# Two-layer conditioned network: state-space and convolution mixer, pooling mixer, MLPs

A Trainium2 kernel in Tile, and a series of changes to it. Each change is traced through the code, then its result is given.

The kernel normalises and modulates 512 tokens of width 1024, then runs a bidirectional state-space mixer with a gated convolution branch, followed by MLP and pooling stages. Many matrix products use F32R operands split by `split` into a high part and a remainder, and `mm3` adds three products in a PSUM bank. Phase tables (`ph`, `EB`, `Er`, `Ei`) and power tables (`PG`, `PO`) are built on the Vector engine, with copies on the Scalar engine, and consumed in `NST` = 8 steps of `GQ` = 4 groups. The `ENG` strings select the engine of many elementwise operations, and tagged pools bound the number of live tiles. The order between engines, and the reuse of slots, follows from the tracked reads and writes of each tile.

## The inputs

The reference program's inputs, by name, type and shape:

~~~text
x: float32 [1, 512, 1024]
c: float32 [1, 1024]
ctx: float32 [1, 256, 1024]
c_ctx: float32 [1024]
w_ada: float32 [2, 1024, 6144]
b_ada: float32 [2, 6144]
norm_mix_g: float32 [2, 1024]
norm_mlp_g: float32 [2, 1024]
w_in: float32 [1, 1024, 1536]
w_out: float32 [1, 1024, 1024]
s5_lam_re: float32 [1, 2, 32, 64]
s5_lam_im: float32 [1, 2, 32, 64]
s5_log_step: float32 [1, 2, 32]
s5_b_re: float32 [1, 2, 32, 64, 16]
s5_b_im: float32 [1, 2, 32, 64, 16]
s5_c_re: float32 [1, 2, 32, 16, 64]
s5_c_im: float32 [1, 2, 32, 16, 64]
s5_d: float32 [1, 512]
s5_w_glu: float32 [1, 512, 512]
conv_w: float32 [1, 31, 512]
conv_b: float32 [1, 512]
conv_ln_g: float32 [1, 512]
conv_ln_b: float32 [1, 512]
pool_w: float32 [1, 4, 256, 256]
pool_b: float32 [1, 4, 256]
pool_scale: float32 [1, 1024]
mlp_w1: float32 [2, 1024, 4096]
mlp_w2: float32 [2, 4096, 1024]
final_g: float32 [1024]
~~~

## The kernel

This version passes the check below. Parts that the changes do not touch are left out, as marked.

~~~python
import math
import numpy as np
import concourse.bass as bass
import concourse.tile as tile
from concourse import mybir
F32 = mybir.dt.float32
F32R = mybir.dt.float32r
I32 = mybir.dt.int32
AF = mybir.ActivationFunctionType
OP = mybir.AluOpType
PSUM = bass.MemoryType.PSUM
DRAM = bass.MemoryType.DRAM
D = 1024
L = 512
LC = 256
KT = 8
NG = 32
PH = 16
T = 8
NCH = L // T
NCC = LC // T
NJ = NCH + NCC
FF = 4096
EPS = 1e-6
CONVK = 31
WINS = (2, 4, 8, 16)
NLEV = 7
GQ = 4
NST = NG // GQ
VP = L + 31
X4 = L + 28
SLOT = 544
RING0 = (3, 2, 2)
RING1 = (4, 3, 3)
NTMP = 6
PACE = "000000001201010013323223210322001332222132021330"
ENG = dict(
    wg="VVVV", gl="VVVV", yl="VVVV", ge="S", z="S", ul="VVVVVVVV", ucl="VVVVVVVV", pos="VVVVVVVV", ph="V", bb="V", eb="V",
    g="VVVVVVVVVVVVVVVVVVVVVVVVVVVVVVVVVVVVVVVVVVVVVVVV", e="VVVVVVVVVVVVVVVVVVVVVVVVVVVVVVVVVVVVVVVVVVVVVVVV", o="VVVVVVVVVVVVVVVVVVVVVVVVVVVVVVVVVVVVVVVVVVVVVVVV",
    ra="VVVVVVVVVVVVVVVV", um="VVVVVVVVVVVVVVVVVVVVVVVVVVVVVVVV", ua="VVVVVVVVVVVVVVVVVVVVVVVVVVVVVVVV",
    wv="VVVVVVVV", ln="VVVV", wo="VVVVVVVVVVVVVVVV",
    w="VVVVVVVV", wdb="VVVVVVVV", wub="VVVVVVVV",
    hp="VVVVVVVV", sq="V", tn="VVVVVVVV", nc="V", nl="VVVVVVVV",
    tp="V", pa="VVVVVVVV", pc="VSSVSSVS", pl="VVVVVVVV",
    rq="VSVVVSSS", hc="SSVVVVVS", hl="VVVVVVVV",
)
GLT = "mnsc"
WT = "cc"
YB = 1
AT = "c"
GWT = (("g", "g", "g", "g"), ("cv", "cv", "cv", "GT"))
REV = (1,)
CWH = ("h", "h", "h", "wraw")
WSEQ = ("1A", "0A", "0B", "1B")
NT = "m"
ZS = 1
UT = "smsmsmsm"
GTG = "mm"
KTG = "mn"
KQ = "P"
XQ = "P"
OQ = "P"
FOG = 2
FILL0 = ("v0 a3", "", "")
FILL = ("v1", "", "c0 v2 a2", "c1 c2 v3", "a3 y", "c3", "h k a4 n", "w7 z", "g w9 w9")
NREST = (1, 1, 1, 1, 2, 2, 2, 2)
NB = 16
LB = 5
CORD = ((), (), (), (0, 1), (2, 3, 4), (), (), (5, 6, 7))
SLOTS = dict(e=7, g=4, cv=3)
HALF = (slice(0, L // 2), slice(L // 2, L))
POOLSRC = (slice(0, 264), slice(264, L))
# ... lines 73 to 78 left out
GELU_C = 2.0 * math.sqrt(2.0 / math.pi)
SM = {}
# ... lines 81 to 85 left out
SMW = _o
def body(tc, I, out, dbg=None):
    nc = tc.nc
    V, S, G, PE = nc.vector, nc.scalar, nc.gpsimd, nc.tensor
    dma = nc.sync.dma_start
    def dq(t, i):
        return S.dma_start if t[i % len(t)] == "S" else dma
    def tt(e, o, a, b, op):
        e.tensor_tensor(o, a, b, op=op)
    def mul(e, o, a, b):
        e.tensor_tensor(o, a, b, op=OP.mult)
    def add(e, o, a, b):
        e.tensor_tensor(o, a, b, op=OP.add)
    def sub(e, o, a, b):
        e.tensor_tensor(o, a, b, op=OP.subtract)
    def ts(o, a, s1, op0, s2=None, op1=None):
        if s2 is None:
            V.tensor_scalar(o, a, s1, None, op0=op0)
        else:
            V.tensor_scalar(o, a, s1, s2, op0=op0, op1=op1)
    def stt(o, a, s, b, op0, op1):
        V.scalar_tensor_tensor(o, a, s, b, op0=op0, op1=op1)
    def f(ap):
        return ap.bitcast(F32)
    def E(what, i):
        t = ENG[what]
        return {"V": V, "G": G, "S": S}[t[i % len(t)]]
    def EC(what, i=0):
        return [E(what, 6 * i + k) for k in range(6)]
    def copy(e, o, a):
        if e is S:
            S.activation(o, a, AF.Copy)
        else:
            e.tensor_copy(o, a)
    def split(o_h, o_l, src, eh, el):
        copy(eh, o_h, src)
        sub(el, o_l, src, f(o_h))
    def mm3(ps, wh, wl, xh, xl, first, last):
        PE.matmul(ps, wh, xh, start=first, stop=False)
        PE.matmul(ps, wh, xl, start=False, stop=False)
        PE.matmul(ps, wl, xh, start=False, stop=last)
    with tc.tile_pool(name="persist", bufs=1) as P, tc.tile_pool(name="ps", bufs=1, space=PSUM) as PS:
        nh = P.tile([128, KT, L], F32R, name="nh")
        nl = P.tile([128, KT, L], F32R, name="nl")
        sm = P.tile([128, SMW], F32, name="sm")
        ident = P.tile([128, 128], F32, name="ident")
        ones = P.tile([128, 128], F32, name="ones")
        mod = P.tile([128, 2, 6, KT], F32, name="mod")
        def smv(n):
            o, w = SM[n]
            return sm[:, o:o + w]
        bada = smv("bada").rearrange("p (l m) -> p l m", l=2)
        gv = smv("g").rearrange("p (s m) -> p s m", s=5)
        cv = smv("cv").rearrange("p (s j) -> p s j", s=3)
        def rsqrt_small(ps_ap, m, n, scale):
            x = P.tile([128, 4], F32, name="rs_x", tag="rs_x", bufs=2)[:m, :n]
            y = P.tile([128, 4], F32, name="rs_y", tag="rs_y", bufs=2)[:m, :n]
            ts(x, ps_ap, scale, OP.mult, EPS, OP.add)
            tt(G, y, x, mhalf[:m, :n], OP.pow)
            return y
        def blocks(ntok):
            nj = -(-ntok // 128)
            while ntok % nj:
                nj += 1
            return nj, ntok // nj
        def bcast_rsqrt(sums, ntok, dim, tag="m"):
            nj, m = blocks(ntok)
            ps = bank("ps_ms", tag)
            for j in range(nj):
                for i, sq in enumerate(sums):
                    PE.matmul(ps[:m, j:j + 1], sq[:, j * m:(j + 1) * m], ones[:, 0:1], start=i == 0,
                              stop=i == len(sums) - 1)
            y = rsqrt_small(ps[:m, :nj], m, nj, 1.0 / dim)
            dg = tmp("dg")[:m, 0:ntok]
            mul(V, dg.rearrange("p (a b) -> p a b", a=nj), ident[:m, None, :m].to_broadcast([m, nj, m]),
                y[:, :, None].to_broadcast([m, nj, m]))
            pr = bank("ps_r", tag)
            PE.matmul(pr[:, :ntok], ones[:m], dg, start=True, stop=True)
            return pr[:, :ntok]
        def bank(nm, tag):
            return PS.tile([128, 512], F32, name=nm, tag=tag, bufs=dict(s=4, c=2, m=1, n=1)[tag])
        def tmp(nm, n=512, dt=F32):
            return P.tile([128, 512], dt, name=nm, tag="t", bufs=NTMP)[:, :n]
        def htile(nm, shape):
            return P.tile(shape, F32, name=nm, tag="H", bufs=1)
        dma(sm, I["sm"])
        G.memset(ones, 1.0)
        mhalf = P.tile([128, 4], F32, name="mhalf")
        G.memset(mhalf, -0.5)
        G.memset(ident, 0.0)
        G.affine_select(out=ident, in_=ident, compare_op=OP.not_equal, fill=1.0, base=0,
                        pattern=[[-1, 128]], channel_multiplier=1)
        class Ring:
            def __init__(self, pool, bufs):
                self.pool, self.bufs = pool, bufs
            def raw(self, src, shape):
                w = self.pool.tile([128] + list(shape), F32, name="wraw", tag="wraw", bufs=self.bufs[0])
                dma(w, src)
                return w
            def get(self, src, shape, eh=S, el=V):
                w = self.raw(src, shape)
                wh = self.pool.tile([128] + list(shape), F32R, name="whi", tag="whi", bufs=self.bufs[1])
                wl = self.pool.tile([128] + list(shape), F32R, name="wlo", tag="wlo", bufs=self.bufs[2])
# ... lines 189 to 197 left out
        def load_x(t, src):
            for d0 in range(0, KT, 2):
                dma(t[:, d0:d0 + 2], I[src][:, d0:d0 + 2])
        def add_pos(e, t, d):
            hv = t[:, d].rearrange("p (r c) -> p r c", r=8)
            pe = posr[:, d, :, None] if d < 4 else posc[:, d - 4, None, :]
            add(e, hv, hv, pe.to_broadcast([128, 8, 64]))
        def add_pos_k(e, t, d):
            hv = t[:, d].rearrange("p (k r m) -> p k r m", k=T, r=8)
            if d < 4:
                pe = posr[:, d, None, :, None]
            else:
                pe = posc[:, d - 4].rearrange("p (m k) -> p k m", k=T)[:, :, None, :]
            add(e, hv, hv, pe.to_broadcast([128, T, 8, 8]))
# ... lines 212 to 223 left out
        def norm_scale(h, tk, a, b):
            n = tk.stop - tk.start
            R = bcast_rsqrt(sumsq(h, tk), n, D)
            for d in range(KT):
                t = tmp("tn", n)
                stt(t, h[:, d, tk], a(d), R, OP.mult, OP.mult)
                yield d, t, b(d)
        def split_shift(o_h, o_l, t, b):
            S.activation(o_h, t, AF.Identity, bias=b)
            stt(o_l, t, b, f(o_h), OP.add, OP.subtract)
        def mlp_norm(h, l, tk):
            for d, t, b in norm_scale(h, tk, lambda d: mod[:, l, 4, d:d + 1], lambda d: mod[:, l, 3, d:d + 1]):
                split_shift(nh[:, d, tk], nl[:, d, tk], t, b)
        def out_proj(ring, h, d, parts, tk, tags="sc"):
            n = tk.stop - tk.start
            ps = bank("ps_o", tags[d % 2])[:, :n]
            for part in parts:
                wh, wl = ring.get(I["wout"][d, part], [4, 128], el=E("wo", 2 * d + part))
                for kt in range(4):
                    x = 4 * part + kt
                    mm3(ps, wh[:, kt], wl[:, kt], nh[:, x, tk], nl[:, x, tk],
                        part == parts[0] and kt == 0, part == parts[-1] and kt == 3)
            stt(h[:, d, tk], ps, mod[:, 0, 2, d:d + 1], h[:, d, tk], OP.mult, OP.add)
        def mixer0(P0):
            ring = Ring(P0, RING0)
            PG = P0.tile([128, 2, NG, T], F32, name="PG")
            PO = P0.tile([128, 2, NG, T], F32, name="PO")
            ph = P0.tile([128, 2, NLEV, NG], F32, name="ph")
            R8 = P0.tile([128, NG], F32, name="R8")
            EB = P0.tile([128, 2, NG, NB], F32, name="EB")
            Bb = P0.tile([128, 2, NG, PH], F32, name="Bb")
            Cc = P0.tile([128, 2, NG, PH], F32, name="Cc")
            dsk = P0.tile([PH, NG], F32, name="dsk")
            Dd = P0.tile([PH, NG, PH], F32, name="Dd")
            S2 = P0.tile([128, KT, 32], F32, name="S2")
            sel = P0.tile([128, 32], F32, name="sel")
            def w4(nm, tag, dt=F32, n=512):
                w = SLOT if tag == "cv" else 512
                return P0.tile([128, w], dt, name=nm, tag=tag, bufs=SLOTS[tag])[:, :n]
            lre = P0.tile([128, NG], F32, name="lre")
            lim = P0.tile([128, NG], F32, name="lim")
            lst = P0.tile([128, NG], F32, name="lst")
# ... lines 266 to 269 left out
            ctx = P0.tile([128, KT, LC], F32, name="ctx", tag="A")
            G.memset(S2, 0.0)
            cs = P0.tile([128, 2, KT], F32, name="cs")
# ... lines 273 to 276 left out
            def ada_half(src):
                r = []
                for i in range(2):
                    w = w4("wah", "g")
                    dma(w.rearrange("p (k m) -> p k m", m=128), src[:, 4 * i:4 * i + 4])
                    r += [w[:, k * 128:k * 128 + 128] for k in range(4)]
                return r
            def ada_full(src):
                w = ring.raw(src, [KT, 128])
                return [w[:, k] for k in range(KT)]
            def ada_pe(srcs, ld, tag="n"):
                n = len(srcs)
                ws = [l(src) for l, src in zip(ld, srcs)]
                def go():
# ... lines 291 to 296 left out
                    a = P0.tile([128, 256], F32, name="ada", tag="ada", bufs=1)[:, :n * 128]
# ... lines 298 to 303 left out
            scr = P0.tile([128, NG * 128], F32, name="scr", tag="U")
            used = [0]
            def small(n=NG, dt=F32):
                r = scr[:, used[0]:used[0] + n]
                used[0] += n
                return r.bitcast(dt) if dt is not F32 else r
            sx = P0.tile([128, 2, L], F32, name="sx", tag="ysb")
# ... lines 311 to 322 left out
            def norm_c():
                qs = []
                for d in range(0, KT, 2):
                    q = w4("sq", "cv")
                    S.activation(q.rearrange("p (a b) -> p a b", a=2), ctx[:, d:d + 2], AF.Square)
                    if qs:
                        add(V, qs[0], qs[0], q)
                    qs.append(q)
                add(V, qs[0][:, 0:LC], qs[0][:, 0:LC], qs[0][:, LC:2 * LC])
                copy(S, Rs[1], bcast_rsqrt([qs[0][:, 0:LC]], LC, D))
            Br_, Bi_ = (P0.tile([128, NG * PH], F32, name="Bx", tag="K2", bufs=2) for _ in range(2))
            ux = [bank("ux", "s") for _ in range(4)]
            uc = [bank("uc", "c") for _ in range(2)]
            ab = P0.tile([128, KT, 2, 2], F32, name="ab")
            adas, wus = {}, {}
            def u_load(d):
                adas[d] = ada_pe([I["wada0"][d, 0], I["wada0"][d, 1]], (ada_half, ada_full))
                wus[d] = w4("wu", "e")
                dma(wus[d], I["win_u"][d])
                if d == 0:
                    dma(ctx, I["ctxT"])
                if d == 2:
                    dma(lim, I["lam"][:, 1])
                    dma(Br_, I["B"][:, 0])
                    dma(Bi_, I["B"][:, 1])
                if d == 3:
                    dma(Cc, I["C"])
                    dma(dsk, I["dsk"])
            def u_ada(d):
                p2 = adas[d]()
                bd = bada[:, 0].rearrange("p (m d) -> p m d", d=KT)[:, 0:2, d, None].to_broadcast([128, 2, 2])
                add(V, ab[:, d], p2, bd)
                ts(ab[:, d, 1], ab[:, d, 1], 1.0, OP.add, gv[:, 0, d:d + 1], OP.mult)
            whl = {}
            def u_mod(src, R, n, d, v, oh, ol, el):
                t = tmp("tn", n)
                stt(t, src, ab[:, d, 1, v:v + 1], R, OP.mult, OP.mult)
                split_shift(oh, ol, t, ab[:, d, 0, v:v + 1])
            def u_mm(xh, xl, d, dst):
                wh, wl = whl[d]
                for i, ps in enumerate(dst):
                    ks = slice(128 * i, 128 * i + 128)
                    PE.matmul(ps, xh[:, ks], wh, start=d == 0, stop=False)
                    PE.matmul(ps, xh[:, ks], wl, start=False, stop=False)
                    PE.matmul(ps, xl[:, ks], wh, start=False, stop=d == KT - 1)
            def w_step(d):
                whl[d] = w4("wuh", "e", F32R), w4("wul", "e", F32R)
                split(*whl[d], wus[d], S, V)
            def x_step(d):
                u_mod(x0[:, d], Rs[0], L, d, 0, nh[:, d], nl[:, d], E("ul", d))
                u_mm(nh[:, d], nl[:, d], d, ux)
            def c_step(d):
                c2 = w4("c2", "cv", F32R)
                ch, cl = c2[:, 0:LC], c2[:, LC:2 * LC]
                u_mod(ctx[:, d], Rs[1], LC, d, 1, ch, cl, E("ucl", d))
                u_mm(ch, cl, d, uc)
            def expm(x, n, e_out, em_out):
# ... lines 380 to 392 left out
                if em_out is not None:
                    ts(em_out, s, -1.0, OP.add)
                    mul(V, p, p, s)
                    add(V, em_out, em_out, p)
            def cmul(e, orr, oi, ar, ai, br, bi, t):
                mul(e[0], orr, ar, br)
                mul(e[1], t, ai, bi)
                sub(e[2], orr, orr, t)
                mul(e[3], oi, ar, bi)
                mul(e[4], t, ai, br)
                add(e[5], oi, oi, t)
            dt_, a2, ea, em = small(), small(2 * NG), small(2 * NG), small(2 * NG)
            PW = small(2 * (T + 1) * NG).rearrange("p (r k q) -> p r k q", r=2, q=NG)
            def discretise():
                ts(lre, lre, -1e-4, OP.min)
                expm(lst, NG, dt_, None)
                mul(V, a2[:, 0:NG], lre, dt_)
                ts(a2[:, NG:2 * NG], a2[:, 0:NG], float(T), OP.mult)
                expm(a2, 2 * NG, ea, em)
                V.tensor_copy(R8, ea[:, NG:2 * NG])
                NA = 2 * NG
                ang, mi, mf, z, sn, co, cm1 = (small(NA, dt) for dt in (F32, I32, F32, F32, F32, F32, F32))
                mul(V, ang[:, 0:NG], lim, dt_)
                ts(ang[:, NG:NA], ang[:, 0:NG], float(T), OP.mult)
                ts(mi, ang, 1.0 / (2 * math.pi), OP.mult)
                V.tensor_copy(mf, mi)
                stt(ang, mf, -PI2A, ang, OP.mult, OP.add)
                stt(ang, mf, -PI2B, ang, OP.mult, OP.add)
                stt(ang, mf, -PI2C, ang, OP.mult, OP.add)
                ts(ang, ang, 0.5, OP.mult)
                mul(V, z, ang, ang)
                ts(sn, z, 1.0 / math.factorial(13), OP.mult)
                for i in (11, 9, 7, 5, 3):
                    stt(sn, sn, (-1.0) ** ((i - 1) // 2) / math.factorial(i), z, OP.add, OP.mult)
                stt(sn, sn, 1.0, ang, OP.add, OP.mult)
                ts(co, z, 1.0 / math.factorial(12), OP.mult)
                for i in (10, 8, 6, 4, 2):
                    stt(co, co, (-1.0) ** (i // 2) / math.factorial(i), z, OP.add, OP.mult)
                ts(co, co, 1.0, OP.add)
                stt(ph[:, 1, 0:2].rearrange("p a b -> p (a b)"), sn, 2.0, co, OP.mult, OP.mult)
                stt(cm1, sn, -2.0, sn, OP.mult, OP.mult)
                ts(ph[:, 0, 0:2].rearrange("p a b -> p (a b)"), cm1, 1.0, OP.add)
                tph = small(2 * NG).rearrange("p (a b) -> p a b", a=2)
                for lv in range(2, LB + 2):
                    cmul(EC("ph"), ph[:, 0, lv], ph[:, 1, lv], ph[:, 0, lv - 1], ph[:, 1, lv - 1], ph[:, 0, lv - 1],
                         ph[:, 1, lv - 1], tph[:, 0])
                for ri, x in enumerate((co, sn)):
                    copy(S, EB[:, ri, :, 0], x[:, NG:NA])
                lmr, lmi = small(), PW[:, 1, 1]
                G.memset(PW[:, 0, 0], 1.0)
                G.memset(PW[:, 1, 0], 0.0)
                mul(V, lmr, em[:, 0:NG], ph[:, 0, 0])
                add(V, lmr, lmr, cm1[:, 0:NG])
                mul(V, lmi, ea[:, 0:NG], ph[:, 1, 0])
                mul(V, PW[:, 0, 1], ea[:, 0:NG], ph[:, 0, 0])
                n = 1
                tpw = small(4 * NG)
                while n < T:
                    pr, pi = (PW[:, x, n][:, None, :].to_broadcast([128, n, NG]) for x in (0, 1))
                    cmul([V] * 6, PW[:, 0, n + 1:2 * n + 1], PW[:, 1, n + 1:2 * n + 1], PW[:, 0, 1:n + 1],
                         PW[:, 1, 1:n + 1], pr, pi, tpw[:, :n * NG].rearrange("p (a b) -> p a b", a=n))
                    n *= 2
                den, t1, cfr, cfi = small(), small(), small(), small()
# ... lines 456 to 466 left out
                mul(V, cfi, cfi, den)
                for ri in range(2):
                    copy(S, PG[64:128, ri], PW[64:128, ri, 7::-1, :].rearrange("p a b -> p b a"))
                    copy(S, PG[0:64, ri], PW[0:64, ri, 0:8, :].rearrange("p a b -> p b a"))
                    copy(S, PO[0:64, ri], PW[0:64, ri, 1:9, :].rearrange("p a b -> p b a"))
                    copy(S, PO[64:128, ri], PW[64:128, ri, 8:0:-1, :].rearrange("p a b -> p b a"))
                return cfr, cfi
            def discretise_b(cfr, cfi):
                mul(V, Dd, ident[0:PH, None, 0:PH].to_broadcast([PH, NG, PH]), dsk[:, :, None].to_broadcast([PH, NG, PH]))
                def bc(ap):
                    return ap[:, :, None].to_broadcast([128, NG, PH])
                def gh(t):
                    return t.rearrange("p (g h) -> p g h", g=NG)
                t = gh(w4("tb", "cv")[:, :512])
                cmul(EC("bb"), Bb[:, 0], Bb[:, 1], gh(Br_), gh(Bi_), bc(cfr), bc(cfi), t)
            def phases():
                te = small(NG * NB // 2)
                n, lv = 1, 1
                while n < NB:
                    pr, pi = (ph[:, x, lv, :, None].to_broadcast([128, NG, n]) for x in (0, 1))
                    cmul(EC("eb"), EB[:, 0, :, n:2 * n], EB[:, 1, :, n:2 * n], EB[:, 0, :, 0:n], EB[:, 1, :, 0:n], pr, pi,
                         te[:, 0:NG * n].rearrange("p (q m) -> p q m", q=NG))
                    n *= 2
                    lv += 1
            def step_params(st):
                qs = slice(GQ * st, GQ * st + GQ)
                if st % 3 == 2:
                    Or, Oi = (hslice(2 * CWN + i * OW, OW).rearrange("p (q t h) -> p q t h", q=GQ, t=T + 2) for i in range(2))
                    Kt = hslice(2 * CWN + 2 * OW, GQ * T * PH)
                else:
                    Or, Oi = (P0.tile([128, GQ, T + 2, PH], F32, name=n, tag=n, bufs=2) for n in ("Or", "Oi"))
                    Kt = P0.tile([128, GQ * T * PH], F32, name="Kt", tag="K2", bufs=2)
                Kt = Kt.rearrange("p (q m) -> p q m", q=GQ)
                def pk(ap):
                    return ap[:, qs, :, None].to_broadcast([128, GQ, T, PH])
                def hk(ap):
                    return ap[:, qs, None, :].to_broadcast([128, GQ, T, PH])
                def v4(t):
                    return t.rearrange("p (q k h) -> p q k h", q=GQ, k=T)
                gr = w4("gr", "g")
                gi = w4("gi", "g")
                t = v4(w4("tg", "g"))
                cmul(EC("g", st), v4(gr), v4(gi), pk(PG[:, 0]), pk(PG[:, 1]), hk(Bb[:, 0]), hk(Bb[:, 1]), t)
                GT = P0.tile([128, GQ, 2, 128], F32, name="GT", tag="GT", bufs=1)
                for qp in range(GQ // 2):
                    ps = bank("ps_g", GTG[qp])
                    for q2 in range(2):
                        for ri in range(2):
                            qq = qp * 2 + q2
                            PE.transpose(ps[:, (q2 * 2 + ri) * 128:(q2 * 2 + ri + 1) * 128],
                                         (gr, gi)[ri][:, qq * 128:(qq + 1) * 128], ident)
                    copy(S, GT[:, qp * 2:qp * 2 + 2].rearrange("p a b c -> p (a b c)"), ps)
                Er = P0.tile([128, GQ, NJ], F32, name="Er", tag="Er", bufs=2)
                Ei = P0.tile([128, GQ, NJ], F32, name="Ei", tag="Ei", bufs=2)
                te = w4("te", "g")
                mid = NJ // 2
                na = mid // NB - 1
                copy(S, Er[:, :, mid:mid + NB], EB[:, 0, qs])
                copy(S, Ei[:, :, mid:mid + NB], EB[:, 1, qs])
                full = [128, GQ, na, NB]
                pr, pi = (ph[:, x, LB:LB + na, qs].rearrange("p a q -> p q a")[:, :, :, None].to_broadcast(full) for x in (0, 1))
                er, ei = (EB[:, x, qs, None, :].to_broadcast(full) for x in (0, 1))
                cmul(EC("e", st), *(t[:, :, mid + NB:NJ].rearrange("p q (a b) -> p q a b", a=na) for t in (Er, Ei)), er, ei,
                     pr, pi, te[:, 0:GQ * na * NB].rearrange("p (q a b) -> p q a b", q=GQ, a=na))
                copy(S, Er[:, :, mid - 1::-1], Er[:, :, mid:NJ])
                S.activation(Ei[:, :, mid - 1::-1], Ei[:, :, mid:NJ], AF.Copy, scale=-1.0)
                Rt = P0.tile([128, GQ, NJ], F32, name="Rt", tag="Rt", bufs=1)
                G.memset(Rt[:, :, 0:1], 0.0)
                copy(S, Rt[:, :, 1:NJ], R8[:, qs][:, :, None].to_broadcast([128, GQ, NJ - 1]))
                t = v4(w4("to", "g"))
                om = slice(1, T + 1)
                cmul(EC("o", st), Or[:, :, om], Oi[:, :, om], pk(PO[:, 0]), pk(PO[:, 1]), hk(Cc[:, 0]), hk(Cc[:, 1]), t)
                S.activation(Oi[:, :, om], Oi[:, :, om], AF.Copy, scale=-1.0)
                for lo, x in ((0, 0), (64, T + 1)):
                    copy(S, Or[lo:lo + 64, :, x], Cc[lo:lo + 64, 0, qs])
                    S.activation(Oi[lo:lo + 64, :, x], Cc[lo:lo + 64, 1, qs], AF.Copy, scale=-1.0)
                kf, kb = bank("ps_k", KTG[0]), bank("ps_k", KTG[1])
                for qq in range(GQ):
                    q = GQ * st + qq
                    for lo, ps, t0 in ((0, kf, 0), (64, kb, 2)):
                        for ri, Ox in ((0, Or), (1, Oi)):
                            PE.matmul(ps[32 * qq:32 * qq + PH, 0:T * PH],
                                      Bb[lo:lo + 64, ri, q],
                                      Ox[lo:lo + 64, qq, t0:t0 + T].rearrange("p a b -> p (a b)"), start=ri == 0,
                                      stop=ri == 1, tile_position=(lo, 32 * qq))
                n = (T - 1) * PH
                stage = P0.tile([PH, GQ, 15 * PH], F32, name="stage", tag="stage", bufs=1)
                for qq in range(GQ):
                    r = slice(32 * qq, 32 * qq + PH)
                    copy(S, stage[:, qq, 0:n], kb[r, 0:n])
                    copy(S, stage[:, qq, n:], kf[r, 0:T * PH])
                    add(V, stage[:, qq, n:n + PH], stage[:, qq, n:n + PH], kb[r, n:n + PH])
                add(V, stage[:, :, n:n + PH], stage[:, :, n:n + PH], Dd[:, qs])
                for k in range(T):
                    dq(KQ, k)(Kt[16 * k:16 * k + 16], stage[:, :, PH * k:PH * k + T * PH])
                return dict(Or=Or, Oi=Oi, Kt=Kt, GT=GT, Er=Er, Ei=Ei, Rt=Rt)
            def step_main(st, W, ysb):
                q0 = GQ * st
                vs = []
                for ri in range(2):
# ... lines 567 to 573 left out
                    vs.append(ps[:, 0:GQ * NJ].rearrange("p (q j) -> p q j", q=GQ))
                def wj(nm, n=NJ):
                    return w4(nm, "e")[:, 0:GQ * n].rearrange("p (q j) -> p q j", q=GQ)
                def wpair(nm):
                    t = w4(nm, "e").rearrange("p (x q j) -> p x q j", x=2, q=GQ)
                    return t[:, 0], t[:, 1]
# ... lines 580 to 586 left out
                def fl(x):
                    return x.rearrange("p q j -> p (q j)")
# ... lines 589 to 613 left out
                ni = GQ // 2
                i0 = (st % (NST // 2)) * ni
                S.activation(ysb[:, :, i0:i0 + ni].rearrange("p k i h -> p i k h"),
                             ps[:, 0:ni * 128].rearrange("p (i k h) -> p i k h", i=ni, k=T), AF.Copy)
            ges = []
            def y_out(bb, ysb):
                xs = [w4("yx", "e"), w4("yx", "e")]
                for k4 in range(2):
# ... lines 622 to 625 left out
                    for gh in range(2):
                        dst = xs[gh].rearrange("p (c k) -> p k c", k=T)[:, k4 * 4:k4 * 4 + 4]
                        src = ps.rearrange("p (k g c) -> p g k c", k=4, g=2)[:, gh]
                        copy(S, dst, src)
                for gh in range(2):
                    x = xs[gh]
                    t = P0.tile([128, 512], F32, name="ge", tag="ge", bufs=4)
                    ges.append(t)
                    S.activation(t, x, AF.Square)
                    if E("ge", 2 * bb + gh) is S:
                        S.activation(t, t, AF.Identity, bias=ones[:, 0:1], scale=0.044715)
                    else:
                        ts(t, t, 0.044715, OP.mult, 1.0, OP.add)
                    mul(V, t, t, x)
                    S.activation(t, t, AF.Sigmoid, scale=GELU_C)
                    mul(V, t, t, x)
                    b = 2 * bb + gh
                    split(nh[:, b], nl[:, b], t, S, E("yl", b))
            def vgt(j):
                pss = []
                for m in range(2):
                    wh, wl = ring.get(I["win_vg"][2 * j + m], [KT, 128], el=E("wv", 2 * j + m))
                    ps = bank("ps_vg", "c")
                    for kt in range(KT):
                        mm3(ps, wh[:, kt], wl[:, kt], nh[:, kt], nl[:, kt], kt == 0, kt == KT - 1)
                    pss.append(ps)
                sg = w4("sg", "cv")
                S.activation(sg, pss[0], AF.Sigmoid)
                vp = w4("vpad", "cv", n=VP)
                G.memset(vp[:, 0:15], 0.0)
                G.memset(vp[:, L + 15:VP], 0.0)
                mul(V, vp[:, 15:15 + L].rearrange("p (c k) -> p k c", k=T),
                    pss[1].rearrange("p (k c) -> p k c", k=T), sg.rearrange("p (k c) -> p k c", k=T))
                return vp
            def conv(j, vp):
# ... lines 661 to 663 left out
                CW = hslice(j % 2 * CWN, CWN) if CWH[j] == "h" else P0.tile([128, CWN], F32, name="CW", tag=CWH[j], bufs=RING0[0])
                CW = CW.rearrange("p (a b c) -> p a b c", a=4, b=8)
                mul(G, CW.rearrange("p a b c -> p (a b) c"), cw[:, j, :, None].to_broadcast([128, 32, 32]),
                    sel[:, None, :].to_broadcast([128, 32, 32]))
                ps = bank("ps_cv", "c")
                for tg in range(8):
                    for cg in range(4):
                        PE.matmul(ps[32 * cg:32 * cg + 32], CW[:, cg, tg], x4[:, cg, 4 * tg:4 * tg + L],
                                  start=tg == 0, stop=tg == 7, tile_position=(0, 32 * cg))
                c = cvt[:, 4 * X4 + j * L:4 * X4 + (j + 1) * L]
                S.activation(c, ps, AF.Identity, bias=cv[:, 0, j:j + 1])
                return c
            def conv_norm(cacc):
                s, t = tmp("ln1"), tmp("ln2")
                add(V, s, cacc[0], cacc[1])
                add(V, t, cacc[2], cacc[3])
                add(V, s, s, t)
                pm = bank("ps_mu", NT)
                PE.matmul(pm, ones, s, start=True, stop=True)
                mu = tmp("mu")
                S.activation(mu, pm, AF.Copy, scale=1.0 / 512)
                for j in range(4):
                    sub(E("ln", j), cacc[j], cacc[j], mu)
                s2 = tmp("ln3")
                for j in range(4):
                    if j == 0:
                        S.activation(s2, cacc[j], AF.Square)
                    else:
                        t = tmp("ln4")
                        S.activation(t, cacc[j], AF.Square)
                        add(V, s2, s2, t)
                R = bcast_rsqrt([s2], L, 512, NT)
                for j in range(4):
                    xn = cacc[j]
                    mul(V, xn, xn, R)
                    t = tmp("ln5")
                    S.activation(t, xn, AF.Sigmoid, bias=cv[:, 2, j:j + 1], scale=cv[:, 1, j:j + 1])
                    S.activation(xn, xn, AF.Identity, bias=cv[:, 2, j:j + 1], scale=cv[:, 1, j:j + 1])
                    mul(V, xn, xn, t)
                    split(nh[:, 4 + j], nl[:, 4 + j], xn, S, V)
            gw = []
            def gt_tile():
                return P0.tile([128, GQ * 256], F32R, name="gw", tag="GT", bufs=1)[:, 0:512]
            def glu_load():
                for j in range(4):
                    w = ring.raw(I["wglu"][j], [4, 128]).rearrange("p a b -> p (a b)")
                    wh, wl = (w4("gw", t[j], F32R) if t[j] != "GT" else gt_tile() for t in GWT)
                    split(wh, wl, w, S, E("wg", j))
                    gw.append([t.rearrange("p (a b) -> p a b", a=4) for t in (wh, wl)])
            def glu_gate():
                pss = [bank("ps_gl", GLT[j]) for j in range(4)]
                def mms(j, ks, terms, first, last):
                    wh, wl = gw[j]
                    for k in ks:
                        for i, t in enumerate(terms):
                            PE.matmul(pss[j], wl[:, k] if t == "l" else wh[:, k], nl[:, k] if t == "x" else nh[:, k],
                                      start=first and k == ks[0] and i == 0, stop=last and k == ks[-1] and i == len(terms) - 1)
                for j in range(4):
                    mms(j, (0, 1), "hlx", True, False)
                for j in range(4):
                    mms(j, (2, 3), "hl", False, False)
                glu = []
                for j in range(4):
                    mms(j, (2, 3), "x", False, True)
                    sg = w4("glu", "e")
                    S.activation(sg, pss[j], AF.Sigmoid)
                    glu.append(sg)
                for j in range(4):
                    y = ges[j]
                    mul(V, y, y, glu[j])
                    split(nh[:, j], nl[:, j], y, S, E("gl", j))
            QS = []
            u_load(0)
            u_ada(0)
            norm_x()
            u_load(1)
            w_step(0)
            x_step(0)
            u_ada(1)
            norm_c()
            cf = None
            for d in range(1, KT):
                if d + 1 < KT:
# ... lines 747 to 759 left out
            Z = P0.tile([96, NG, T, PH], F32, name="Z", tag="A")
            U = P0.tile([128, NG, 128], F32, name="U", tag="U")
            for z in range(ZS):
                gs_ = slice(z * NG // ZS, (z + 1) * NG // ZS)
                for i, ps in enumerate(ux):
                    for k2 in range(2):
                        copy(E("z", k2), Z[0:64, gs_, T - 1 - 2 * i - k2, :],
                             ps[64 * k2:64 * k2 + 64].rearrange("p (g h) -> p g h", g=NG)[:, gs_])
                for i, ps in enumerate(uc):
                    for k2 in range(4):
                        copy(E("z", k2), Z[64:96, gs_, T - 1 - 4 * i - k2, :],
                             ps[32 * k2:32 * k2 + 32].rearrange("p (g h) -> p g h", g=NG)[:, gs_])
            for i in range(0, NG, 4):
                ps = bank("ps_u", UT[i // 4])
                for g in range(4):
                    PE.transpose(ps[:, g * 96:(g + 1) * 96], Z[:, i + g].rearrange("p k h -> p (k h)"),
                                 ident[0:96, 0:96])
                pv = ps[:, 0:384].rearrange("p (g j) -> p g j", g=4)
                us = U[:, i:i + 4]
                copy(S, us[:, :, NCC:128], pv)
                copy(S, us[:, :, 0:NCC], pv[:, :, NCH:NJ])
            hx = htile("hx", [128, KT * L])
            CWN = 4 * 8 * 32
            OW = GQ * (T + 2) * PH
            def hslice(o, n):
                return hx[:, o:o + n]
            cvt = P0.tile([128, 4 * X4 + 4 * L], F32, name="cvt", tag="A")
            x4 = cvt[:, 0:4 * X4].rearrange("p (c t) -> p c t", c=4)
            cw = smv("cw").rearrange("p (j x) -> p j x", j=4)
            def ada_rest(m, d):
                p2 = ada_pe([I["wada0b"][m - 2, d], I["wada0b"][m - 2, d + 1]], (ada_full, ada_full), AT)()
                add(V, mod[:, 0, m, d:d + 2], p2[:, :, 0], bada[:, 0, m * KT + d:m * KT + d + 2])
            rest = [(m, d) for m in (2, 3, 4) for d in range(0, KT, 2)]
            ysbs = []
            cacc = []
            vps = []
            hh = []
            oparts = [(int(x[0]), "AB".index(x[1]), d) for x in WSEQ for d in range(KT)]
            def fill(what):
                for x in what.split():
                    if x[0] == "v":
                        vps.append(vgt(int(x[1])))
# ... lines 802 to 809 left out
                    elif x == "n":
                        conv_norm(cacc)
                    elif x == "h":
                        hh.append(htile("h", [128, KT, L]))
# ... lines 814 to 828 left out
            for st in range(NST):
                if st % (NST // 2) == 0:
                    ysbs.append(P0.tile([128, T, 8, PH], F32, name="ysb", tag=("ysb", "ysb2")[st * 2 // NST if YB == 2 else 0]))
# ... lines 832 to 839 left out
        with tc.tile_pool(name="pre", bufs=1) as P0:
            EPOS = (V, G, V, G, V, G, V, G)
            h, oparts = mixer0(P0)
        with tc.tile_pool(name="main", bufs=1, reuse_waits="tile") as M:
            crow = M.tile([128, D], F32, name="crow", tag="junk")
            csil = M.tile([128, D], F32, name="csil", tag="csil")
# ... lines 846 to 854 left out
            def ada_dve(l, m, d, idx):
                w = ring.raw(I["wadaT"][idx], [D])
                junk = M.tile([128, D], F32, name="junk", tag="junk", bufs=1)
                r = M.tile([128, 1], F32, name="adr", tag="adr", bufs=4)
                V.scalar_tensor_tensor(junk, w, 1.0, csil, op0=OP.mult, op1=OP.mult, accum_out=r)
                ts(mod[:, l, m, d:d + 1], r, bada[:, l, m * KT + d:m * KT + d + 1], OP.add)
            def take(pace=list(PACE)):
                for _ in range(int(pace.pop(0)) if pace else len(jobs)):
                    if jobs:
                        jobs.pop(0)()
            def big(nm, shape, dt=F32R):
                return M.tile([128, 8 * 528], dt, name=nm, tag=nm[:2], bufs=2)[:, 0:math.prod(shape)].rearrange(
                    "p (%s) -> p %s" % ((" ".join("abcdef"[:len(shape)]),) * 2),
                    **dict(zip("abcdef", shape)))
            hid = {}
            def up(l, q, tk=slice(0, L), el="w"):
# ... lines 871 to 874 left out
                for i in range(8):
# ... lines 876 to 879 left out
                    t = M.tile([128, 512], F32, name="rl", tag="rl", bufs=3)[:, :n]
# ... lines 881 to 886 left out
                    take()
            def down(l, q, tk=slice(0, L), el="w"):
                n = tk.stop - tk.start
                hh, hl = hid[q]
                for d in range(KT):
                    wh, wl = ring.get(I["w2"][l, q, d], [8, 128], el=E(el, d))
                    ps = bank("ps_2", "sc"[d % 2])[:, :n]
                    for i in range(8):
                        mm3(ps, wh[:, i], wl[:, i], hh[:, i, tk], hl[:, i, tk], i == 0, i == 7)
                    stt(h[:, d, tk], ps, mod[:, l, 5, d:d + 1], h[:, d, tk], OP.mult, OP.add)
                    take()
            def run(l, order):
                for fn, q in order:
                    fn(l, q)
                    if fn is down:
                        del hid[q]
            def fin_sc(l, m, gi):
                ts(mod[:, l, m], mod[:, l, m], 1.0, OP.add)
                mul(V, mod[:, l, m], mod[:, l, m], gv[:, gi])
            gs = M.tile([128, 2, KT], F32, name="gs")
            def fin_pool():
                mul(V, gs[:, 0], mod[:, 1, 2], smv("psc"))
                mul(V, gs[:, 1], gs[:, 0], smv("pb"))
# ... lines 910 to 920 left out
            PWT = (("junk", "csil"), ("pw0", "pw1"))
            pw = []
            for i in range(2):
                w = ring.raw(I["pw"][2 * i:2 * i + 2].rearrange("g p m k c -> p g m k c"), [2, 2, 2, 128])
                pw.append([M.tile([128, 2, 2, 2, 128], F32R, name="pw", tag=t, bufs=1) for t in PWT[i]])
                split(*pw[i], w, S, V)
            xps = M.tile([128, KT, 288], F32, name="xps")
            G.memset(xps[:, :, 8:16], 0.0)
            G.memset(xps[:, :, 280:288], 0.0)
            def pool_half(x):
                src, tk = POOLSRC[x], HALF[x]
                n, ns = tk.stop - tk.start, src.stop - src.start
                for d, t, b in norm_scale(h, src, lambda d: mod[:, 1, 1, d:d + 1], lambda d: mod[:, 1, 0, d:d + 1]):
# ... lines 934 to 944 left out
                    while w < win:
                        width -= w
                        nxt = M.tile([128, 272], F32, name="xs", tag="xs", bufs=3)[:, :width]
# ... lines 948 to 954 left out
                    if ne:
                        tm = M.tile([128, 8], F32, name="pe", tag="pe", bufs=2)[:, :ne]
# ... lines 957 to 985 left out
            for tk in HALF:
# ... lines 987 to 991 left out
                R = bcast_rsqrt(sums, n, D)
# ... lines 993 to 996 left out
EDGE = {0: (0, 0, 0), 1: (1, 3, 0), 2: (4, 8, 0), 3: (11, 19, 0)}
def edge(gi, side, n, cnt):
    base = EDGE[gi][side]
    return cnt[:, base:base + n]
# ... lines 1001 to 1011 left out
def pos_tables():
    quarter = D // 4
    omega = (1.0 / (10000.0 ** (np.arange(quarter, dtype=np.float32) / quarter))).astype(np.float32)
    def emb(n):
        ang = np.arange(n, dtype=np.float32)[:, None] * omega[None, :]
        e = np.concatenate([np.sin(ang), np.cos(ang)], axis=-1).astype(np.float32)
        return np.ascontiguousarray(e.T.reshape(4, 128, n).transpose(1, 0, 2)).reshape(128, 4 * n)
    return emb(8), emb(64)
def layout(inp):
    a = {k: np.asarray(v) for k, v in inp.items()}
    X = {}
    def feat(v):
        return v.reshape(-1, 128).T
# ... lines 1025 to 1054 left out
    def lanes(v):
        return v[0][:, perm].transpose(0, 2, 1).reshape(128, NG)
# ... lines 1057 to 1059 left out
    def bl(v):
        return v[0][:, perm].transpose(0, 2, 1, 3).reshape(128, NG * PH)
    def cl(v):
        return v[0][:, perm].transpose(0, 3, 1, 2).reshape(128, NG, PH)
# ... lines 1064 to 1071 left out
def kernel(**inputs):
# ... lines 1073 to 1076 left out
    X = layout(inputs)
    arrays, aps = {}, {}
    for name, v in X.items():
        arrays[f"in_{name}"] = v
        aps[name] = nc.dram_tensor(f"in_{name}", v.shape, mybir.dt.from_np(v.dtype), kind="ExternalInput").ap()
    o = nc.dram_tensor("out_0", (128, KT, L), F32, kind="ExternalOutput").ap()
# ... lines 1083 to 1088 left out
~~~

## The check

Each version is built for the chip and then run in the instruction-level simulator with its race detector on. The run must end, and the outputs must be finite and agree with the reference within bounds. A version can fail by a data race (a PSUM bank conflict among them), a semaphore race, a deadlock, NaN or inf, wrong values, a read of memory that it has not written, or a refusal by the build. The simulator fills memory that was never written with NaN and refuses most reads of bytes that still belong to an earlier tile. Tile gives a tile its slot at its first write; tiles of one tag take their slots in the order in which the code first writes them, while other ready work may be reordered; a deadlock over slots is found when the kernel is built.

## Change 1, to the kernel above

~~~diff
--- before.py
+++ after.py
@@ -640,7 +640,7 @@
                     S.activation(t, t, AF.Sigmoid, scale=GELU_C)
                     mul(V, t, t, x)
                     b = 2 * bb + gh
-                    split(nh[:, b], nl[:, b], t, S, E("yl", b))
+                    split(nh[:, b], nl[:, b], t, V, E("yl", b))
             def vgt(j):
                 pss = []
                 for m in range(2):
@@ -675,9 +675,9 @@
                 return c
             def conv_norm(cacc):
                 s, t = tmp("ln1"), tmp("ln2")
-                add(V, s, cacc[0], cacc[1])
-                add(V, t, cacc[2], cacc[3])
-                add(V, s, s, t)
+                add(G, s, cacc[0], cacc[1])
+                add(G, t, cacc[2], cacc[3])
+                add(G, s, s, t)
                 pm = bank("ps_mu", NT)
                 PE.matmul(pm, ones, s, start=True, stop=True)
                 mu = tmp("mu")
@@ -700,7 +700,7 @@
                     S.activation(t, xn, AF.Sigmoid, bias=cv[:, 2, j:j + 1], scale=cv[:, 1, j:j + 1])
                     S.activation(xn, xn, AF.Identity, bias=cv[:, 2, j:j + 1], scale=cv[:, 1, j:j + 1])
                     mul(V, xn, xn, t)
-                    split(nh[:, 4 + j], nl[:, 4 + j], xn, S, V)
+                    split(nh[:, 4 + j], nl[:, 4 + j], xn, V, G)
             gw = []
             def gt_tile():
                 return P0.tile([128, GQ * 256], F32R, name="gw", tag="GT", bufs=1)[:, 0:512]
~~~

The change moves the high-part copy of the `y_out` split to the Vector engine, the first three sums of `conv_norm` to GpSimd, and that function's final split to Vector and GpSimd. Two things are to be checked: whether every operand that `G` now takes in `conv_norm` lies in SBUF, and whether `nh` and `nl` still receive a rounded high part and its exact remainder with `V` making the copy.

`conv` returns `c = cvt[:, 4 * X4 + j * L:4 * X4 + (j + 1) * L]`, a slice of an SBUF tile that `S.activation(c, ps, AF.Identity, bias=cv[:, 0, j:j + 1])` fills out of PSUM. `s` and `t` come from `tmp`, so they are [128, 512] tiles of the SBUF pool `P`. In the last split `G` subtracts `nh[:, 4 + j]` from `xn` into `nl[:, 4 + j]`; `nh` and `nl` also belong to `P`, and `xn` is `cacc[j]`. The PSUM tile `pm` is touched by `PE` and `S` alone. GpSimd, which the Trainium skill's PSUM page bars from that memory, meets none of it. The first writes of tag `t` keep their order.

`copy` with `V` issues `tensor_copy` into the F32R tile `nh`, a type that `V` already writes in `nl`. `sub` then forms `t` minus the bits actually stored in `nh[:, b]`, so the low part is the remainder of that very rounding. The write and the read of `nh[:, b]` are tracked, so a wait separates them although both run on `V`. The pair stays consistent.

Verdict: it passes the check.

Result: the version passed the check.

## Change 2, to the kernel above

~~~diff
--- before.py
+++ after.py
@@ -700,7 +700,7 @@
                     S.activation(t, xn, AF.Sigmoid, bias=cv[:, 2, j:j + 1], scale=cv[:, 1, j:j + 1])
                     S.activation(xn, xn, AF.Identity, bias=cv[:, 2, j:j + 1], scale=cv[:, 1, j:j + 1])
                     mul(V, xn, xn, t)
-                    split(nh[:, 4 + j], nl[:, 4 + j], xn, S, V)
+                    split(nh[:, 4 + j], nl[:, 4 + j], xn, V, G)
             gw = []
             def gt_tile():
                 return P0.tile([128, GQ * 256], F32R, name="gw", tag="GT", bufs=1)[:, 0:512]
@@ -729,9 +729,10 @@
                     S.activation(sg, pss[j], AF.Sigmoid)
                     glu.append(sg)
                 for j in range(4):
-                    y = ges[j]
+                    y = tmp("yg")
+                    add(V, y, f(nh[:, j]), f(nl[:, j]))
                     mul(V, y, y, glu[j])
-                    split(nh[:, j], nl[:, j], y, S, E("gl", j))
+                    split(nh[:, j], nl[:, j], y, V, E("gl", j))
             QS = []
             u_load(0)
             u_ada(0)
@@ -777,7 +778,7 @@
                 pv = ps[:, 0:384].rearrange("p (g j) -> p g j", g=4)
                 us = U[:, i:i + 4]
                 copy(S, us[:, :, NCC:128], pv)
-                copy(S, us[:, :, 0:NCC], pv[:, :, NCH:NJ])
+                copy(V, us[:, :, 0:NCC], pv[:, :, NCH:NJ])
             hx = htile("hx", [128, KT * L])
             CWN = 4 * 8 * 32
             OW = GQ * (T + 2) * PH
~~~

The change rebuilds the gated value in `glu_gate` from `nh` and `nl` in a new `yg` temporary instead of reading `ges[j]`, and moves two splits and one `U` copy to other engines. Two things are to be checked: whether `nh[:, j]` and `nl[:, j]` still hold the `y_out` pair when `add` reads them, and whether `yg` always finds a free slot among the `NTMP` slots of tag `t`.

`y_out` writes its pairs at `b = 2 * bb + gh`, indices 0 to 3, while `conv_norm` writes 4 to 7. In `glu_gate` every `mms` call stands above the last loop and reads these same pairs as moving operands. Inside that loop, index `j` is rewritten only by the `split` that follows its own `add`. So `add` reads the pair that the gate's matmuls used, and high part plus remainder restores the value up to the rounding of the low part.

Each `yg` is first written by `add` and read by `mul` and by both halves of `split`, all on `V` because `gl="VVVV"`. Its last reader stands before the next `add`, so no `yg` waits for a later one. `glu[j]` is made in the loop above without a slot of tag `t`. Earlier occupants of the six slots have their readers in earlier code.

The moved `U` copy has one PSUM input and fills columns 0 to 31, beside the 32 to 127 of `S`; the accesses of `S` and `V` to that bank are serialised. The split on `G` touches SBUF only.

Verdict: it passes the check.

Result: the version passed the check.

## Change 3, to the kernel above

This one passes the check and is taken as given; a later change starts from it.

~~~diff
--- before.py
+++ after.py
@@ -24,7 +24,7 @@
 EPS = 1e-6
 CONVK = 31
 WINS = (2, 4, 8, 16)
-NLEV = 7
+NLEV = 10
 GQ = 4
 NST = NG // GQ
 VP = L + 31
@@ -436,8 +436,11 @@
                 for lv in range(2, LB + 2):
                     cmul(EC("ph"), ph[:, 0, lv], ph[:, 1, lv], ph[:, 0, lv - 1], ph[:, 1, lv - 1], ph[:, 0, lv - 1],
                          ph[:, 1, lv - 1], tph[:, 0])
-                for ri, x in enumerate((co, sn)):
-                    copy(S, EB[:, ri, :, 0], x[:, NG:NA])
+                n, one, two = LB + 2, slice(LB, LB + 2), LB + 1
+                pr, pi = (ph[:, x, two, None, :].to_broadcast([128, 2, NG]) for x in (0, 1))
+                cmul(EC("ph"), ph[:, 0, n:n + 2], ph[:, 1, n:n + 2], ph[:, 0, one], ph[:, 1, one], pr, pi, tph)
+                cmul(EC("ph"), ph[:, 0, n + 2], ph[:, 1, n + 2], ph[:, 0, n + 1], ph[:, 1, n + 1], ph[:, 0, LB],
+                     ph[:, 1, LB], tph[:, 0])
                 lmr, lmi = small(), PW[:, 1, 1]
                 G.memset(PW[:, 0, 0], 1.0)
                 G.memset(PW[:, 1, 0], 0.0)
@@ -481,6 +484,8 @@
                 cmul(EC("bb"), Bb[:, 0], Bb[:, 1], gh(Br_), gh(Bi_), bc(cfr), bc(cfi), t)
             def phases():
                 te = small(NG * NB // 2)
+                G.memset(EB[:, 0, :, 0:1], 1.0)
+                G.memset(EB[:, 1, :, 0:1], 0.0)
                 n, lv = 1, 1
                 while n < NB:
                     pr, pi = (ph[:, x, lv, :, None].to_broadcast([128, NG, n]) for x in (0, 1))
@@ -519,17 +524,14 @@
                 Er = P0.tile([128, GQ, NJ], F32, name="Er", tag="Er", bufs=2)
                 Ei = P0.tile([128, GQ, NJ], F32, name="Ei", tag="Ei", bufs=2)
                 te = w4("te", "g")
-                mid = NJ // 2
-                na = mid // NB - 1
-                copy(S, Er[:, :, mid:mid + NB], EB[:, 0, qs])
-                copy(S, Ei[:, :, mid:mid + NB], EB[:, 1, qs])
+                copy(S, Er[:, :, 0:NB], EB[:, 0, qs])
+                copy(S, Ei[:, :, 0:NB], EB[:, 1, qs])
+                na = NJ // NB - 1
                 full = [128, GQ, na, NB]
                 pr, pi = (ph[:, x, LB:LB + na, qs].rearrange("p a q -> p q a")[:, :, :, None].to_broadcast(full) for x in (0, 1))
                 er, ei = (EB[:, x, qs, None, :].to_broadcast(full) for x in (0, 1))
-                cmul(EC("e", st), *(t[:, :, mid + NB:NJ].rearrange("p q (a b) -> p q a b", a=na) for t in (Er, Ei)), er, ei,
-                     pr, pi, te[:, 0:GQ * na * NB].rearrange("p (q a b) -> p q a b", q=GQ, a=na))
-                copy(S, Er[:, :, mid - 1::-1], Er[:, :, mid:NJ])
-                S.activation(Ei[:, :, mid - 1::-1], Ei[:, :, mid:NJ], AF.Copy, scale=-1.0)
+                cmul(EC("e", st), *(t[:, :, NB:NJ].rearrange("p q (a b) -> p q a b", a=na) for t in (Er, Ei)), er, ei, pr, pi,
+                     te[:, 0:GQ * na * NB].rearrange("p (q a b) -> p q a b", q=GQ, a=na))
                 Rt = P0.tile([128, GQ, NJ], F32, name="Rt", tag="Rt", bufs=1)
                 G.memset(Rt[:, :, 0:1], 0.0)
                 copy(S, Rt[:, :, 1:NJ], R8[:, qs][:, :, None].to_broadcast([128, GQ, NJ - 1]))
~~~

## Change 4, to the kernel above

~~~diff
--- before.py
+++ after.py
@@ -24,7 +24,7 @@
 EPS = 1e-6
 CONVK = 31
 WINS = (2, 4, 8, 16)
-NLEV = 7
+NLEV = 10
 GQ = 4
 NST = NG // GQ
 VP = L + 31
@@ -436,8 +436,11 @@
                 for lv in range(2, LB + 2):
                     cmul(EC("ph"), ph[:, 0, lv], ph[:, 1, lv], ph[:, 0, lv - 1], ph[:, 1, lv - 1], ph[:, 0, lv - 1],
                          ph[:, 1, lv - 1], tph[:, 0])
-                for ri, x in enumerate((co, sn)):
-                    copy(S, EB[:, ri, :, 0], x[:, NG:NA])
+                n, one, two = LB + 2, slice(LB, LB + 2), LB + 1
+                pr, pi = (ph[:, x, two, None, :].to_broadcast([128, 2, NG]) for x in (0, 1))
+                cmul(EC("ph"), ph[:, 0, n:n + 2], ph[:, 1, n:n + 2], ph[:, 0, one], ph[:, 1, one], pr, pi, tph)
+                cmul(EC("ph"), ph[:, 0, n + 2], ph[:, 1, n + 2], ph[:, 0, n + 1], ph[:, 1, n + 1], ph[:, 0, LB],
+                     ph[:, 1, LB], tph[:, 0])
                 lmr, lmi = small(), PW[:, 1, 1]
                 G.memset(PW[:, 0, 0], 1.0)
                 G.memset(PW[:, 1, 0], 0.0)
~~~

The change raises `NLEV` to 10 and, in `discretise`, puts products that fill three more `ph` levels where the copies of `co` and `sn` into `EB` stood. Two things are to be checked: whether the new `cmul` calls read only `ph` levels already written and stay within `ph` and `tph`, and whether `EB[:, :, :, 0]` is written before `phases` and `step_params` read it.

`LB` is 5, so `for lv in range(2, LB + 2)` writes levels 2 to 6, and levels 0 and 1 come from `sn`, `co` and `cm1`. With `n` = 7 the first new `cmul` reads levels 5 and 6, writes 7 and 8, and uses `tph` in its full [128, 2, `NG`] shape. The second reads levels 8 and 5 and writes 9, the last of `NLEV` = 10. Every level read is written and every index is inside its tile.

`EB` is a [128, 2, `NG`, `NB`] tile. The removed lines `copy(S, EB[:, ri, :, 0], x[:, NG:NA])` were the writes of entry 0. The loop in `phases` writes `n:2 * n`, which for `n` = 1, 2, 4, 8 covers entries 1 to 15 only. Its first instruction is `mul(e[0], orr, ar, br)` with `ar` = `EB[:, 0, :, 0:1]`, an operand of which no element has been written. That read comes before `step_params` copies `EB` into `Er`. A chip would take leftover bytes there and spread them over all sixteen entries.

Verdict: it reads memory that it has not written, or goes out of bounds.

Result: the version read memory that it had not written, or went out of bounds.

~~~text
RuntimeError: Attempt to read data for sbuf tensor EB_82 (id: 17) accessed memory that's uninitialized
~~~

## Change 5, on top of change 3

~~~diff
--- before.py
+++ after.py
@@ -436,11 +436,8 @@
                 for lv in range(2, LB + 2):
                     cmul(EC("ph"), ph[:, 0, lv], ph[:, 1, lv], ph[:, 0, lv - 1], ph[:, 1, lv - 1], ph[:, 0, lv - 1],
                          ph[:, 1, lv - 1], tph[:, 0])
-                n, one, two = LB + 2, slice(LB, LB + 2), LB + 1
-                pr, pi = (ph[:, x, two, None, :].to_broadcast([128, 2, NG]) for x in (0, 1))
-                cmul(EC("ph"), ph[:, 0, n:n + 2], ph[:, 1, n:n + 2], ph[:, 0, one], ph[:, 1, one], pr, pi, tph)
-                cmul(EC("ph"), ph[:, 0, n + 2], ph[:, 1, n + 2], ph[:, 0, n + 1], ph[:, 1, n + 1], ph[:, 0, LB],
-                     ph[:, 1, LB], tph[:, 0])
+                for ri, x in enumerate((co, sn)):
+                    copy(S, EB[:, ri, :, 0], x[:, NG:NA])
                 lmr, lmi = small(), PW[:, 1, 1]
                 G.memset(PW[:, 0, 0], 1.0)
                 G.memset(PW[:, 1, 0], 0.0)
~~~

The change removes from `discretise` the two products that fill the upper `ph` levels and puts back the copies of `co` and `sn` into the first entry of `EB`. Two things are to be checked: whether `EB[:, :, :, 0]` holds the start value the table needs after both these copies and the memsets in `phases`, and whether every level of `ph[:, :, LB:LB + na]` is written before `step_params` reads it.

The restored copies write `co` and `sn`, the half-step phase, into entry 0 of `EB` inside `discretise`. `phases` multiplies by levels of `ph` that `discretise` makes, and it opens with `G.memset(EB[:, 0, :, 0:1], 1.0)` and its zero counterpart. Both touch the same bytes as the copies, so the later memsets win, and the table starts from 1 + 0i. Its doubling loop uses levels 1 to 4 of `ph`, all written.

`ph` has `NLEV` = 10 levels. Levels 0 and 1 come from the sine and cosine lines, and `for lv in range(2, LB + 2)` fills 2 to 6. The deleted products were the writes of 7, 8 and 9. `step_params` still computes `na = NJ // NB - 1` = 5 and reads `ph[:, x, LB:LB + na, qs]`, levels 5 to 9. At `st` = 0 the first `mul` of that `cmul` takes `pr` as its second input: two of its five levels hold data and three were never written. On a chip, columns 48 to 95 of `Er` and `Ei` would be built from leftover bytes.

Verdict: it reads memory that it has not written, or goes out of bounds.

Result: the version read memory that it had not written, or went out of bounds.

~~~text
RuntimeError: Attempt to read data for sbuf tensor ph_80 (id: 15) accessed memory that's partially uninitialized
~~~
